# A change to a kernel

A Trainium2 kernel in raw Bass. Each change is traced through the code before it is run; then its result is given, and at the end why.

## The inputs

From the reference program:

~~~python
D_MODEL = 1024
BATCH = 1
SEQ = 512
DEPTH = 1
DEC_BATCH = 8
DEC_SEQ = 4
PAST_LEN = 4096
PAGE_SIZE = 128
MIX_WIDTH = D_MODEL
GROUP_W = MIX_WIDTH // 4
D_FF = 2816
NORM_EPS = 1e-6
A_CONV = 3
A_COLS = 3 * GROUP_W
B_CONV = 31
B_LN_EPS = 1e-5
B_COLS = 2 * GROUP_W
C_HEAD = 64
C_HEADS = GROUP_W // C_HEAD
C_DECAY_LORA = 32
C_A_LORA = 32
C_V_LORA = 16
C_G_LORA = 64
C_GN_EPS = 64e-5
C_COLS = 3 * GROUP_W + C_DECAY_LORA + C_A_LORA + C_G_LORA
POOL_WINDOWS = (2, 4, 8, 16)
POOL_GROUPS = len(POOL_WINDOWS)
POOL_GW = GROUP_W // POOL_GROUPS
POOL_BUF = max(POOL_WINDOWS) - 1
D_COLS = GROUP_W
IN_COLS = A_COLS + B_COLS + C_COLS + D_COLS
kernel_name = 'hymba_style_conv_rwkv7_pool_macaron_decoder_step'
~~~

The reference program's inputs, by name, type and shape:

~~~text
x_prompt: float32 [1, 512, 1024]
x_sample: float32 [8, 4, 1024]
state_conv_a: float32 [1, 8, 2, 256]
state_conv_b: float32 [1, 8, 30, 256]
state_shift_c: float32 [1, 8, 896]
state_wkv_c: float32 [1, 8, 4, 64, 64]
state_pool_d: float32 [1, 8, 15, 256]
ffn1_pre_g: float32 [1, 1024]
ffn1_post_g: float32 [1, 1024]
ffn1_w_gate: float32 [1, 1024, 2816]
ffn1_w_up: float32 [1, 1024, 2816]
ffn1_w_down: float32 [1, 2816, 1024]
mix_pre_g: float32 [1, 1024]
mix_post_g: float32 [1, 1024]
w_in: float32 [1, 1024, 2432]
w_out: float32 [1, 1024, 1024]
a_conv_w: float32 [1, 3, 256]
b_conv_w: float32 [1, 31, 256]
b_conv_b: float32 [1, 256]
b_ln_g: float32 [1, 256]
b_ln_b: float32 [1, 256]
c_mu: float32 [1, 896]
c_w0: float32 [1, 256]
c_w2: float32 [1, 32, 256]
c_a0: float32 [1, 256]
c_a2: float32 [1, 32, 256]
c_g2: float32 [1, 64, 256]
c_v0: float32 [0, 256]
c_v1: float32 [0, 256, 16]
c_v2: float32 [0, 16, 256]
c_k_k: float32 [1, 256]
c_k_a: float32 [1, 256]
c_r_k: float32 [1, 4, 64]
c_ln_g: float32 [1, 256]
c_ln_b: float32 [1, 256]
d_w: float32 [1, 4, 64, 64]
d_scale: float32 [1, 256]
ffn2_pre_g: float32 [1, 1024]
ffn2_post_g: float32 [1, 1024]
ffn2_w_gate: float32 [1, 1024, 2816]
ffn2_w_up: float32 [1, 1024, 2816]
ffn2_w_down: float32 [1, 2816, 1024]
~~~

## The kernel

This version passes the check below. Parts that the changes do not touch are left out, as marked.

~~~python
import numpy as np
from contextlib import ExitStack
import concourse.bass as bass
from concourse import mybir
F32 = mybir.dt.float32
F32R = mybir.dt.float32r
ALU = mybir.AluOpType
ACT = mybir.ActivationFunctionType
MUL, ADD, SUB = ALU.mult, ALU.add, ALU.subtract
P = 128
D = 1024
KD = D // P
NP_, NB, NT = 512, 8, 4
NS = NB * NT
N = NP_ + NS
H = N // 2
HP = NP_ - H
F = 2816
FT = F // P
# ... lines 20 to 28 left out
IN_TILES = (16, 12, 13, 10, 11, 14, 15, 17, 18, 6, 7, 8, 9, 4, 5, 0, 1, 2, 3)
NIN = len(IN_TILES)
# ... lines 31 to 46 left out
LORAW = 256
# ... lines 48 to 81 left out
def program(nc, a, o):
    with ExitStack() as ctx:
        sems = {}
        def S(name):
            if name not in sems:
                sems[name] = ctx.enter_context(nc.semaphore(name))
            return sems[name]
        def sb(name, shape, dt=F32):
            return ctx.enter_context(nc.sbuf_tensor(name, [P] + shape, dt))
        x = sb("x", [KD, N])
        XH = nc.sbuf_base + 31 & ~31
        xh, xl = sb("xh", [KD, N], F32R), sb("xl", [KD, N], F32R)
        RAW, SPL = 2, 4
        raw = sb("raw", [RAW, KD, P])
        WH = nc.sbuf_base + 31 & ~31
        wh, wl = sb("wh", [SPL, KD, P], F32R), sb("wl", [SPL, KD, P], F32R)
        con = sb("con", [NCON])
        par = sb("par", [NPAR])
        lora_w = sb("lora_w", [LORAW])
# ... lines 101 to 104 left out
        st2 = sb("st2", [4, 8])
# ... lines 106 to 133 left out
        kt = at("mix", "kt", [2, N])
# ... lines 135 to 146 left out
        lo, lo2 = lor[:, 0], lor[:, 1]
# ... lines 148 to 199 left out
        ps = ctx.enter_context(nc.psum_tensor("ps", [P, 8, 512], F32))
        def pair(n):
            return ps[:, 2 * n:2 * n + 2, 0:H]
# ... lines 203 to 206 left out
        ident, ones, hb = C_("ident"), C_("ones"), C_("hb")
        hsel = hb.rearrange("p (h c) -> p h c", h=2)[:, :, 0]
# ... lines 209 to 219 left out
        def split_hi(act, u0, i, s, k, skip=0, src=raw):
            loads = (u0 + s) // RAW + 1 - (SKIP % RAW == s % RAW and u0 + s > SKIP)
            act.wait_ge(S(f"w_full{s % RAW}"), i * 32 + 16 * loads)
            act.wait_ge(S("unit_done"), i * 4 + (u0 + s + 1))
# ... lines 224 to 229 left out
        def split_ready(pe, u0, i, s):
            pe.wait_ge(S("w_lo"), i * 4 + (u0 + s + 1 + RAW))
        def unit_done(eng, u0, i, s):
            eng.wait_ge(S("unit_done"), i * 4 + (u0 + s + 1 + SPL))
        def product(pe, out, s, order, right_h, right_l, before=None, opens=True, closes=True, parts=(0, 1)):
            for j in order:
                if before:
                    before(j)
                for left, right in ((wh, right_h), (wh, right_l), (wl, right_h)):
                    first, final = left is wh and right is right_h, left is wl
                    for n in parts:
                        last = pe.matmul(out[:, n], left[:, s, j], right[:, j, n * H:n * H + H], start=first and opens and j == order[0],
                                         stop=final and closes and j == order[-1])
            return last
        def tok(t):
            return slice(128 * t, 128 * t + 128) if t < 4 else slice(N - 128, N)
# ... lines 246 to 261 left out
        def root_act(act):
            act.wait_ge(S("n_first"), 1)
            act.activation(st[:, 1, 0:6], st2[:, 0, 0:6], ACT.Sqrt, scale=1.0 / D, bias=C_("eps", 1)).then_inc(S("n_root"), 1)
        def rb_act(act):
            act.wait_ge(S("n_spread"), 1)
            act.activation(halves(rb[:]), pair(3), ACT.Copy).then_inc(S("n_rb"), 1)
        def stats_dve(dve):
            dve.wait_ge(S("n_sum"), 1)
            dve.tensor_copy(st2[:, 0, 0:6], ps[:, 6, 0:6]).then_inc(S("n_first"), 1)
# ... lines 271 to 293 left out
        def half_root_act(act, n, h, second):
            if second:
                act.wait_ge(S("h_square"), 10 * (n // 2) + 5 * h + 5)
                act.activation(st2[:, 2, trio(h)], st2[:, 0, trio(h)], ACT.Sqrt, scale=1.0 / D, bias=C_("eps", 1)).then_inc(S("n_root"), 1)
# ... lines 298 to 305 left out
        def half_rec_dve(dve, n, h, second):
            root = st2[:, 2, trio(h)] if second else st[:, 1, trio(h)]
            dve.wait_ge(S("n_root"), mark(n, h, second) + 1)
            dve.reciprocal((st2[:, 3] if second else st[:, 2])[:, trio(h)], root).then_inc(S("n_rec"), 1)
        def square_dve(dve, n, h):
# ... lines 311 to 315 left out
            dve.scalar_tensor_tensor(u, ps[:, 2 + h, 3:6], c, r, MUL, MUL).then_inc(S("h_square"), 1)
            dve.wait_ge(S("h_square"), b + 1)
            dve.scalar_tensor_tensor(u, ps[:, 2 + h, 0:3], 2.0, u, MUL, ADD).then_inc(S("h_square"), 1)
# ... lines 319 to 381 left out
        def first_act(act):
            for k in range(KD):
                act.wait_ge(S(f"in_x{k}"), 16)
                act.activation(xh[:, k], x[:, k], ACT.Copy, scale=par_("g0", k)).then_inc(S("n_xh"), 1)
        def first_dve(dve, k):
            dve.wait_ge(S("n_xh"), k + 1)
            dve.scalar_tensor_tensor(xl[:, k], x[:, k], par_("g0", k), xh[:, k].bitcast(F32), MUL, SUB).then_inc(S("n_xl"), 1)
# ... lines 389 to 398 left out
        def high_act(act, n, h, k):
            c = part_of(h)
            act.wait_ge(S("h_x_new"), row(n, h, k) + 1 - KD)
            act.activation(xh[:, k, c], x[:, k, c], ACT.Copy, scale=par_(f"g{n + 1}", k)).then_inc(S("n_xh"), 1)
        def low_dve(dve, n, h, k):
            c = part_of(h)
            dve.wait_ge(S("n_xh"), row(n, h, k) + 1)
            dve.scalar_tensor_tensor(xl[:, k, c], x[:, k, c], par_(f"g{n + 1}", k), xh[:, k, c].bitcast(F32), MUL, SUB
# ... lines 407 to 415 left out
        def last_units_pe(pe, n, u0, first, order, right_h, right_l, free):
            for d in range(4, KD):
                split_ready(pe, u0, 0, first + d)
                free(d)
                product(pe, pair(d - 4), d - 4, order, right_h, right_l, parts=(0,)).then_inc(S("half_done"), 1)
            def second(d, lo, hi):
                return product(pe, pair(d - 4), d - 4, order[lo:hi], right_h, right_l, opens=lo == 0, closes=hi == KD, parts=(1,))
            if n == 5:
                second(4, 0, 5)
                half_sums_pe(pe, n, 0, 0)
                second(4, 5, KD).then_inc(S("unit_done"), 1)
                second(5, 0, 2)
                half_spread_pe(pe, n, 0, 0)
                second(5, 2, KD).then_inc(S("unit_done"), 1)
                second(6, 0, KD).then_inc(S("unit_done"), 1)
                second(7, 0, KD).then_inc(S("unit_done"), 1)
                return
            part = KD if n == 3 else 5
            second(4, 0, KD).then_inc(S("unit_done"), 1)
            last = second(5, 0, part)
            if part == KD:
                last.then_inc(S("unit_done"), 1)
            half_sums_pe(pe, n, 0, 0)
            if part < KD:
                second(5, part, KD).then_inc(S("unit_done"), 1)
# ... lines 441 to 443 left out
            second(6, 2, KD).then_inc(S("unit_done"), 1)
            second(7, 0, KD).then_inc(S("unit_done"), 1)
            half_spread_pe(pe, n, 0, 1)
        def ramp_pe(pe, n, u):
            def come(h, j):
                pe.wait_ge(S("n_xl"), row(n, h, j) + 1)
            pe.wait_ge(S("n_rb"), mark(n, 0, 0) + 1)
            for j in range(KD):
# ... lines 452 to 457 stand in the diff
                    half_sums_pe(pe, n, 1, 0)
                if j == 3:
                    half_sums_pe(pe, n, 1, 1)
                    half_spread_pe(pe, n, 1, 0)
                if j == 4:
                    pe.wait_ge(S("n_rb"), mark(n, 0, 1) + 1)
                    split_ready(pe, u, 0, 3)
                    product(pe, pair(3), 3, range(5), xh, xl, closes=False, parts=(0,))
                if j > 4:
                    product(pe, pair(3), 3, (j,), xh, xl, opens=False, closes=j == KD - 1, parts=(0,))
# ... lines 468 to 470 left out
            for j in range(KD - 2):
                come(1, j)
                for s in range(4):
                    product(pe, pair(s), s, (j,), xh, xl, opens=j == 0, closes=False, parts=(1,))
            for s in range(4):
                product(pe, pair(s), s, (KD - 2, KD - 1), xh, xl, None if s else lambda j: come(1, j), opens=False, parts=(1,)
                        ).then_inc(S("unit_done"), 1)
# ... lines 478 to 544 left out
        def final_dve(dve, leave_half):
# ... lines 546 to 550 left out
            def final_update(h, k):
                dve.wait_ge(S("n_spread"), mark(5, h) + 1)
                dve.scalar_tensor_tensor(tb3[:, k % 3, part_of(h)], f[:, k, part_of(h)], par_("g5", k), ps[:, 4 + h, 0:H], MUL, MUL
# ... lines 554 to 621 left out
        def fast_pool(pool, q, g):
            f0, nf = GROUPS[g]
            with pool.Fori(0, nf // 2) as i:
                for s in range(2):
                    n = 16 * q + f0 - FAST0 + s
                    gate, up = fast_raw(s, 0), fast_raw(s, 1)
# ... lines 628 to 631 left out
                    pool.tensor_tensor(sum_(1), sum_(0), gate[:, 0:4], SUB).then_inc(S("f_sum"), 1)
                    pool.wait_ge(S("f_lo"), i * 10 + (5 * n + 9))
                    pool.tensor_tensor(sum_(2), gate[:, 0:4], up[:, 0:4], SUB).then_inc(S("f_sum"), 1)
                    pool.wait_ge(S("f_sum"), i * 8 + (16 * q + 16 + 4 * n + 2))
                    pool.tensor_tensor(sum_(3), gate[:, 4:8], sum_(1), SUB).then_inc(S("f_sum"), 1)
        def fast_hi(act, q, g, i, s, k, u=None):
# ... lines 638 to 643 left out
            if u is not None:
                act.wait_ge(S("unit_done"), SPL + u - 4 + (1, 2, 2, 3, 4)[k])
            act.activation(left_to(wh, k), left_of(s, k), ACT.Copy).then_inc(S("f_hi"), 1)
        def fast_lo(dve, q, g, i, s, k):
            n = 16 * q + GROUPS[g][0] - FAST0 + s
            dve.wait_ge(S("f_hi"), i * 10 + (5 * n + k + 1))
            dve.tensor_tensor(left_to(wl, k), left_of(s, k), left_to(wh, k).bitcast(F32), SUB).then_inc(S("f_lo"), 1)
        def fast_pe(pe, q, g, i, s, dn):
            f0 = GROUPS[g][0]
            n = 16 * q + f0 - FAST0 + s
            pe.wait_ge(S("h_mul"), i * 2 + (FT * q + f0 + s + 1))
# ... lines 655 to 672 left out
        def fast_copy(act, q, g, i, s, k):
# ... lines 674 to 676 left out
            if k == 0:
                act.wait_ge(S("h_mul"), i * 2 + (FT * q + f0 + s + 1))
            if k == 3:
                act.wait_ge(S("h_lo"), i * 2 + (FT * q + f0 + s + 1))
# ... lines 681 to 687 left out
        def fast_gate(dve, q, g, i, s):
            n = 16 * q + GROUPS[g][0] - FAST0 + s
            dve.wait_ge(S("f_copy"), i * 8 + (4 * n + 4))
            dve.tensor_tensor(h32[:, s % 2, H:N], h32[:, s % 2, H:N], five[s % 2][:], ADD).then_inc(S("f_part"), 1)
            dve.wait_ge(S("f_done"), i * 14 + (7 * (n + 1) + 6))
            dve.tensor_tensor(silu[:, s % 2, H:N], fast_bank(s, 1), silu[:, s % 2, H:N], ADD).then_inc(S("gate"), 1)
        def fast_hidden(dve, q, g, i, s):
            f0 = GROUPS[g][0]
            n = 16 * q + f0 - FAST0 + s
            dve.wait_ge(S("silu"), i * 2 + (FT * q + f0 + s + 1))
# ... lines 698 to 700 left out
            dve.wait_ge(S("h_lo"), i * 2 + (FT * q + f0 + s + 1))
            dve.tensor_tensor(h32[:, s % 2, 0:H], silu[:, s % 2, 0:H], fast_bank(s, 0), MUL).then_inc(S("h_mul"), 1)
# ... lines 703 to 705 left out
        def fast_hidden_hi(act, q, g, i, s):
            act.wait_ge(S("h_mul"), i * 2 + (FT * q + GROUPS[g][0] + s + 1 + 2))
            act.activation(hidden_row(hh, i, s), h32[:, s % 2], ACT.Copy).then_inc(S("h_hi"), 1)
        def fast_hidden_lo(dve, q, g, i, s):
            dve.wait_ge(S("h_hi"), i * 2 + (FT * q + GROUPS[g][0] + s + 1))
            dve.tensor_tensor(hidden_row(hl, i, s), h32[:, s % 2], hidden_row(hh, i, s).bitcast(F32), SUB).then_inc(S("h_lo"), 1)
# ... lines 712 to 737 left out
        def slots_free(act, q, g, s):
            f0, nf = GROUPS[g]
            act.wait_ge(S("f_done"), 7 * (16 * q + f0 - FAST0 + nf) + (2, 4, 6, 7)[s])
            act.wait_ge(S("h_mul"), FT * q + f0 + nf - 1 + 1)
# ... lines 742 to 802 left out
        def rows_hi_act(act, q, k, u):
            act.wait_ge(S("q_row"), 8 * q + 4 + k + 1)
            act.wait_ge(S("unit_done"), SPL + u)
            act.activation(xh[:, k, 0:H], qb[:, 0, 0:H], ACT.Copy)
            act.activation(xh[:, 4 + k], qb[:, 1], ACT.Copy).then_inc(S("q_act"), 1)
        def rows_lo_dve(dve, q, k):
            dve.wait_ge(S("q_act"), 8 * q + 4 + k + 1)
            dve.tensor_tensor(xl[:, k, 0:H], qb[:, 0, 0:H], xh[:, k, 0:H].bitcast(F32), SUB)
            dve.tensor_tensor(xl[:, 4 + k], qb[:, 1], xh[:, 4 + k].bitcast(F32), SUB).then_inc(S("q_lo"), 1)
        def ffn_pool(pool, q, u0):
            done = S("f_sum")
            for k in range(4):
# ... lines 815 to 817 left out
                b11, b12, b21, b22 = qb[:, 0, 0:H], qb[:, 0, H:N], qb[:, 1, 0:H], qb[:, 1, H:N]
# ... lines 819 to 824 left out
            pool.wait_ge(S("unit_done"), SPL + u0 + 2 * GROUPS[0][1])
            for g in (1, 2):
                fast_pool(pool, q, g)
        def ffn_sp(sp, q, u0, begun=0):
            u = u0
            for g, (f0, nf) in enumerate(GROUPS):
                if g:
                    fast_sp(sp, q, g, u)
                    sp.wait_ge(S("f_lo"), 10 + 5 * (16 * q + f0 - FAST0 + nf - 1))
                    for s in range(2):
                        to = raw2[:, s, 0:nf, :].rearrange("p k n -> p (k n)")
                        sp.dma_start(to, a[f"w_d{q}_{g}"][s]).then_inc(S(f"w_full{s}"), 16)
                    sp.wait_ge(S("f_lo"), 10 + 5 * (16 * q + f0 - FAST0 + nf))
                    for s in range(2, KD):
                        load(sp, u, 0, s, a[f"w_d{q}_{g}"][s], nf)
# ... lines 840 to 845 left out
                with sp.Fori(0, 2) as i:
                    for s in range(4):
                        load(sp, u, i, s, a[f"w_d{q}_{g}"][bass.ds(i * 4 + s, 1)].rearrange("a p n -> p (a n)"), nf)
                u += KD
        def ffn_pe(pe, q, u0, n):
# ... lines 851 to 853 left out
            for s in range(0 if q else 4):
                split_ready(pe, u, 0, s)
                if s == 3:
                    pe.wait_ge(S("n_rb"), 1)
                if s == 2:
                    product(pe, pair(s), s, range(KD // 2), xh, xl, closes=False)
                    spread_root_pe(pe)
                    product(pe, pair(s), s, range(KD // 2, KD), xh, xl, opens=False).then_inc(S("unit_done"), 1)
                    continue
                product(pe, pair(s), s, range(KD), xh, xl, input_ready if s == 0 else None).then_inc(S("unit_done"), 1)
                if s == 1:
                    pe.wait_ge(S("in_con"), 48)
                    sums_pe(pe)
            for g, (f0, nf) in enumerate(GROUPS):
                if g:
                    with pe.Fori(0, nf // 2) as i:
# ... lines 870 to 875 stand in the diff
                            pe.wait_ge(S("h_mul"), i * 2 + (FT * q + f0 + s // 2 + 1))
                            pe.wait_ge(S("d_out"), 20 * q + dn + s + 1)
                            product(pe, pair(s), s, range(KD), xh, xl).then_inc(S("unit_done"), 1)
                    u += 2 * nf
                def hidden_ready(j):
                    pe.wait_ge(S("h_lo"), FT * q + f0 + j + 1 + 2)
                def down_free(d):
                    pe.wait_ge(S("d_out"), 20 * q + dn + d + 1)
                if g == 2:
                    for s in range(4):
                        split_ready(pe, u, 0, s)
                        pe.wait_ge(S("h_mul"), FT * q + f0 + nf + 2 - (s < 2))
                        down_free(s)
                        product(pe, pair(s), s, range(nf), hh, hl, hidden_ready if s == 0 else None
                                ).then_inc(S("unit_done"), 1)
                    last_units_pe(pe, 4 * q + 1, u, 0, range(nf), hh, hl, down_free)
                    continue
                with pe.Fori(0, 2) as i:
                    for s in range(4):
                        split_ready(pe, u, i, s)
                        pe.wait_ge(S("h_mul"), FT * q + f0 + nf + 2 - (s < 2))
                        pe.wait_ge(S("d_out"), i * 4 + (20 * q + dn + s + 1))
                        product(pe, pair(s), s, range(nf), hh, hl, hidden_ready if s == 0 else None
                                ).then_inc(S("unit_done"), 1)
                u += KD
                dn += KD
        def silu_act(act, q, i, f0, s):
            act.wait_ge(S("gate"), i * 2 + (FT * q + f0 + s + 1))
            act.activation(silu[:, s % 2], silu[:, s % 2], ACT.Silu).then_inc(S("silu"), 1)
        def hidden_dve(dve, q, u, i, f0, s):
            unit_done(dve, u, i, 2 * s)
            dve.wait_ge(S("h_mul"), i * 2 + (FT * q + f0 + s + 1))
            if q:
                dve.wait_ge(S("n_rb"), mark(3, 1, 1) + 1)
            else:
                dve.wait_ge(S("n_rb"), 1)
            dve.tensor_tensor(halves(silu[:, s % 2]), pair(2 * (s % 2)), halves(rb[:]), MUL).then_inc(S("gate"), 1)
            unit_done(dve, u, i, 2 * s + 1)
            dve.wait_ge(S("silu"), i * 2 + (FT * q + f0 + s + 1))
            dve.wait_ge(S("h_lo"), i * 2 + (FT * q + f0 + s + 1))
            dve.tensor_tensor(halves(h32[:, s % 2]), halves(silu[:, s % 2]), pair(2 * (s % 2) + 1), MUL
                              ).then_inc(S("h_mul"), 1)
            hidden_split_dve(dve, q, i, f0, s)
        def hidden_split_dve(dve, q, i, f0, s):
            dve.wait_ge(S("h_mul"), i * 2 + (FT * q + f0 + s + 1 + 2))
            j = bass.ds(i * 2 + s, 1) if not isinstance(i, int) else slice(2 * i + s, 2 * i + s + 1)
            one = "p a n -> p (a n)"
            dve.tensor_copy(hh[:, j].rearrange(one), h32[:, s % 2]).then_inc(S("h_hi"), 1)
            dve.wait_ge(S("h_hi"), i * 2 + (FT * q + f0 + s + 1))
            dve.tensor_tensor(hl[:, j].rearrange(one), h32[:, s % 2], hh[:, j].rearrange(one).bitcast(F32), SUB
                              ).then_inc(S("h_lo"), 1)
        def down_dve(dve, q, u, g, d, n):
            if g == 2 and d >= 2:
                squares_dve(dve, n, d - 1)
            unit_done(dve, u, 0, d)
            if g == 0:
                dve.tensor_tensor(halves(f[:, d]), pair(d % 4), halves(rb[:]), MUL).then_inc(S("d_out"), 1)
            else:
                dve.wait_ge(S("d_out"), 20 * q + 4 + KD * (g - 1) + d + 1)
                dve.tensor_tensor(halves(f[:, d]), pair(d % 4), halves(f[:, d]), ADD).then_inc(S("d_out"), 1)
# ... lines 936 to 942 left out
        def ffn_act(act, q, u0, n):
# ... lines 944 to 947 left out
            for g, (f0, nf) in enumerate(GROUPS):
                if g:
                    fast_act(act, q, g, u)
                    if g == 2:
                        act.activation(st2[:, 1, 6:7], ones[:, 0:1], ACT.Sqrt)
# ... lines 953 to 958 left out
                    u += KD
                    continue
                for s in range(0 if q == 0 else 4, 4):
                    if s > 1:
                        split_hi(act, u, 0, s, KD)
                    if s == 3:
                        root_act(act)
                        rb_act(act)
                if q:
                    split_hi(act, u + 4, 0, 0, KD)
                silu_act(act, q, 0, f0, 0)
                for s in range(1 if q else 0, 2 * nf - 4):
                    split_hi(act, u + 4, s // 4, s % 4, KD)
                    if s % 2:
                        silu_act(act, q, s // 4, f0, 1 + s % 4 // 2)
                        sums_hi_act(act, q, s // 2)
                u += 2 * nf
                for s in range(KD):
# ... lines 977 to 982 left out
        def ffn_dve(dve, q, u0, n):
# ... lines 984 to 987 left out
            for g, (f0, nf) in enumerate(GROUPS):
# ... lines 989 to 991 left out
                        split_lo(dve, u, 0, s, nf)
                        down_dve(dve, q, u, g, s - 4, n)
                    u += KD
                    continue
                for s in range(0 if q == 0 else 4, 4):
                    if s > 1:
                        split_lo(dve, u, 0, s, KD)
                    if s == 3:
                        stats_dve(dve)
                if q:
                    split_lo(dve, u + 4, 0, 0, KD)
                hidden_dve(dve, q, u, 0, f0, 0)
                if q:
                    rows_mul_dve(dve, q, 0, False)
                for s in range(1 if q else 0, 2 * nf - 4):
                    split_lo(dve, u + 4, s // 4, s % 4, KD)
                    if s % 2:
                        hidden_dve(dve, q, u, s // 4, f0, 1 + s % 4 // 2)
                        sums_lo_dve(dve, q, s // 2)
                    else:
                        rows_mul_dve(dve, q, s // 2, False)
                u += 2 * nf
                for s in range(KD):
                    split_lo(dve, u, 0, s, nf)
                    if s == 1:
                        hidden_dve(dve, q, u - 2 * nf, 0, f0, nf - 1)
# ... lines 1018 to 1025 left out
            def leave_half(h, d):
                if h:
                    unit_done(dve, u - KD, 0, d)
# ... lines 1029 to 1032 left out
                dve.tensor_tensor(f[:, d, c], ps[:, 2 * (d - 4) + h, 0:H], f[:, d, c], ADD).then_inc(S("f_half"), 1)
# ... lines 1034 to 1037 left out
        def in_pair(m):
            return m if m < 4 else m % 2
        OUT_D, OUT_A = 5, 4
        OUT0 = NIN + 1
        def in_out(eng, m):
            eng.wait_ge(S("in_dve"), m + 1)
# ... lines 1044 to 1047 left out
        def pieces(dst, m, at_, pad):
            src = pair(in_pair(m))
            return ((dst[:, pad:pad + H], src[:, 0], rb[:, 0:H]), (dst[:, pad + H:pad + NP_], src[:, 1, 0:HP], rb[:, H:NP_]),
                    (steps(dst, at_, pad), comp(src[:, 1, HP:H]), comp(rb[:, NP_:N])))
# ... lines 1052 to 1058 left out
        def mixer_sp(sp):
            for m in range(NIN):
# ... lines 1061 to 1064 left out
                if m == DD1 + 4:
                    sp.wait_ge(S("so"), 1)
                    sp.dma_start(o["o_shift"], so[:, 0:7 * (1 + NB)].rearrange("p (i c) -> p i c", i=7)).then_inc(S("out_d"), 16)
                    in_out(sp, DD1)
# ... lines 1069 to 1110 left out
        def mixer_pool(pool):
# ... lines 1112 to 1135 left out
            pool.wait_ge(S("lora"), 6)
# ... lines 1137 to 1208 left out
        def rows(c):
# ... lines 1210 to 1344 left out
        def chain_act(act, t, hop):
            k = t % 2
            two = "p (a b) -> p a b"
            if hop in ("in0", "in1"):
                c = int(hop[2])
                act.wait_ge(S("c_injob"), 2 * t + c + 1)
                act.activation(rhs[rows(c)], ps[rows(c), 4 + k, 0:256].rearrange(two, a=2), ACT.Copy).then_inc(S("c_in"), 1)
            if hop in ("u0", "u1"):
                c = int(hop[1])
                act.wait_ge(S("c_ujob"), 2 * t + c + 1)
                act.activation(uv[rows(c), k, :, c], ps[rows(c), 4 + k, 256:512].rearrange(two, a=2), ACT.Copy).then_inc(S("c_u"), 1)
# ... lines 1356 to 1363 left out
            if hop == "y":
                act.wait_ge(S("c_yjob"), t + 1)
                act.activation(yc[:, :, P * t:P * t + P], ps[:, 7, 0:256].rearrange(two, a=2), ACT.Copy).then_inc(S("y_out"), 1)
# ... lines 1367 to 1532 left out
        def q_act(act, step):
            if step == "b_silu":
                for p in range(2):
                    act.wait_ge(S("b_norm"), p + 1)
                    act.activation(yb[:, p], yb[:, p], ACT.Silu, bias=par_("bn", p)).then_inc(S("b_y"), 1)
            if step == "y0":
                unit_done(act, MIX0, 0, NIN - 1)
                in_out(act, NIN - 1)
# ... lines 1541 to 1568 left out
        def spread_samples(pool, n, rows, src):
            sel = con[rows, CCOL["bsel"]:CCOL["bsel"] + 8].unsqueeze(2).to_broadcast([NS, NB, C])
            return pool.tensor_tensor(ex[n][rows].rearrange("p (b c) -> p b c", c=C), src.unsqueeze(1).to_broadcast([NS, NB, C]), sel, MUL)
        def q_pool(pool, step, do):
            if step == "q0":
                pool.wait_ge(S("q0"), 2)
                for n in range(4):
                    p, h = divmod(n, 2)
                    do(spread_samples(pool, n, slice(NS, 2 * NS), qbkv[NS:2 * NS, p, 0, C * h:C * h + C]))
            if step == "q8":
                for n in range(4):
                    p, h = divmod(n, 2)
                    pool.wait_ge(S("q8"), p + 1)
                    do(spread_samples(pool, n, slice(0, NS), qtu[0:NS, p, C * h:C * h + C]))
                    pool.sem_inc(S("ex"), 1)
        def q_dve(dve, step):
# ... lines 1585 to 1588 left out
            for p in range(2):
                if step in ("q1", "q2"):
                    h = int(step[1]) - 1
                    wait_q(dve, 1 + h, p)
                    mask = C_("smask", 64, rows=NS).rearrange("p (k c) -> p k c", k=2)
# ... lines 1594 to 1603 left out
                if step == "q4":
                    wait_q(dve, 4, p)
                    idb = C_("ident", NS, rows=NS).unsqueeze(1).to_broadcast([NS, 2, NS])
# ... lines 1607 to 1629 left out
            if step == "b_mean":
                dve.wait_ge(S("b_mean"), 1)
                for p in range(2):
                    dve.scalar_tensor_tensor(halves(yb[:, p]), pair(1 - side(("b", 0))), -1.0 / G, halves(yb[:, p]), MUL, ADD).then_inc(S("b_cen"), 1)
# ... lines 1634 to 1636 left out
        Y_ORDER = (0, 1, 6, 7, 2, 3, 4, 5)
        y32 = (ya[:, 0], ya[:, 1], yb[:, 0], yb[:, 1], mixf[:, 4], mixf[:, 5], yd[:, 0], yd[:, 1])
        def split_y_hi(act, n):
            act.activation(xh[:, Y_ORDER[n]], y32[Y_ORDER[n]], ACT.Copy).then_inc(S("y_hi"), 1)
        def split_y_lo(dve, n):
            dve.wait_ge(S("y_hi"), n + 1)
            k = Y_ORDER[n]
# ... lines 1644 to 1674 stand in the diff
                        spread_pe(pe, 4 + 2 * p, 5 + 2 * p, p).then_inc(S("kk_spread"), 1)
                if m == 10:
                    for p in range(2):
                        pe.wait_ge(S("kk"), p + 1)
                        pe.wait_ge(S("rk"), p + 1)
                        for n in range(2):
                            last = pe.matmul((A, B)[p][:, n], hb, bo[:, p, n * H:n * H + H], start=True, stop=True)
                        last.then_inc(S("bo_sum"), 1)
                if m == 17:
                    pe.wait_ge(S("bonus"), 2)
                    for p in range(2):
                        pe.wait_ge(S("diff"), p + 1)
                        for n in range(2):
                            last = pe.matmul((A, B)[p][:, n], dwbd[:, p], yd[:, p, n * H:n * H + H], start=True, stop=True)
                        last.then_inc(S("d_map"), 1)
            in_out(pe, NIN - 2)
# ... lines 1691 to 1699 left out
            def part(m, order):
                product(pe, pair(m), (OUT0 + m) % 4, order, xh, xl, y_ready, opens=order[0] == Y_ORDER[0], closes=False)
            chain_pe(pe, 3, "in0")
            freed_all(pe, 0)
            split_ready(pe, MIX0, 0, OUT0)
# ... lines 1705 to 1716 left out
            split_ready(pe, MIX0, 0, OUT0 + 1)
# ... lines 1718 to 1720 left out
            for p in range(2):
                for n in range(2):
                    last = pe.matmul(pair(2 + p)[:, n], hb, yc[:, p, n * H:n * H + H], start=True, stop=True)
# ... lines 1724 to 1726 left out
            for p in range(2):
                for t in range(5):
                    c = (p * 5 + t) * 2
                    last = pe.matmul(ps[:, 4, c:c + 2], kt[:, p, tok(t)], hsel, start=True, stop=True)
# ... lines 1731 to 1737 left out
            for m in range(2):
                product(pe, pair(m), (OUT0 + m) % 4, late, xh, xl, y_ready, opens=False).then_inc(S("unit_done"), 1)
            for m in range(2, 4):
                split_ready(pe, MIX0, 0, OUT0 + m)
                product(pe, pair(m), (OUT0 + m) % 4, Y_ORDER, xh, xl).then_inc(S("unit_done"), 1)
            def out_free(m):
                pe.wait_ge(S("o_out"), m - 3)
            last_units_pe(pe, 3, MIX0, OUT0, Y_ORDER, xh, xl, out_free)
        def spread_pe(pe, big, small, p):
            for t in range(5):
                out, right = (ps[:, big, tok(t)], ident) if t < 4 else (ps[:, small, 0:NS], ident[:, P - NS:P])
# ... lines 1749 to 1752 left out
        def mixer_act(act):
            for m in range(3, NIN + 2):
# ... lines 1755 to 1757 left out
                if m >= 6:
                    split_hi(act, MIX0, 0, m if m < NIN else m + 1, KD, skip=m == NIN - 1)
                if m - 2 in (BG0, BG1):
                    in_out(act, m - 2)
                    act.activation(yb[:, m - 2 - BG0], yb[:, m - 2 - BG0], ACT.Sigmoid).then_inc(S("b_gate"), 1)
                if m == 19:
                    for p in range(2):
                        act.wait_ge(S("d_map"), p + 1)
                        act.activation(halves(yd[:, p]), pair(2 + p), ACT.Copy, scale=par_("ds", p)).then_inc(S("d_out_y"), 1)
                if m == 3:
                    act.wait_ge(S("xm"), 1)
                    act.activation(lo2[0:32], lo[0:32], ACT.Tanh)
                    act.activation(lo2[64:P], lo[64:P], ACT.Sigmoid).then_inc(S("lo2"), 1)
                if m == 5:
                    for p in range(2):
                        act.wait_ge(S("lora"), p + 1)
                        act.activation(halves(bt[:, p]), pair(2 + p), ACT.Sigmoid, bias=par_("w0", p)).then_inc(S("lora_out"), 1)
                if m == 6:
                    for p in range(2):
                        act.wait_ge(S("lora"), 2 + p + 1)
                        act.activation(halves(bh[:, p]), pair(2 + p), ACT.Sigmoid, bias=par_("a0", p)).then_inc(S("lora_out"), 1)
                if m == 7:
                    for p in range(2):
                        act.wait_ge(S("lora"), 4 + p + 1)
                        act.activation(halves(gg[:, p]), pair(2 + p), ACT.Copy).then_inc(S("lora_out"), 1)
# ... lines 1783 to 1789 stand in the diff
                    p = m - 9
                    act.wait_ge(S("dsum"), p + 1)
                    act.activation(pend[:, p, 0:NC_], ll[:, p, 0:NP_].rearrange("p (k c) -> p k c", c=C)[:, :, C - 1], ACT.Exp, scale=-CD)
                    act.activation(pend[:, p, NC_:], comp(ll[:, p, DT])[:, :, NT - 1], ACT.Exp, scale=-CD)
                    act.activation(kt[:, p], ll[:, p], ACT.Exp, scale=CD)
                    act.activation(bt[:, p], bt[:, p], ACT.Exp, scale=-CD)
# ... lines 1796 to 1808 left out
            for p in range(2):
                act.wait_ge(S("c_cen"), p + 1)
                act.activation(kt[:, p], yc[:, p], ACT.Square).then_inc(S("c_sq"), 1)
            act.wait_ge(S("c_sum"), 1)
            act.activation(st[:, 1, 0:20], ps[:, 4, 0:20], ACT.Sqrt, scale=1.0 / C, bias=C_("eps", 1, 2)).then_inc(S("c_root"), 1)
# ... lines 1814 to 1826 left out
        def mixer_dve(dve):
# ... lines 1828 to 1833 left out
            def fill(count):
                nonlocal taps
                for _ in range(count):
# ... lines 1837 to 1850 left out
            def shifted(n):
                j, w = C_TILE[n], n % 2
                dst = {LORA: lo, K0: kp[:, 0], K1: kp[:, 1], R0: ar[:, 0, 1], R1: ar[:, 1, 1], V0: v[:, 0], V1: v[:, 1]}[n]
                row, t_ = pc[:, j], tmp2[:, w]
                four = row[:, 513:].rearrange("p (b c) -> p b c", c=5)
                in_out(dve, n)
# ... lines 1857 to 1864 left out
            def pool_means():
                dve.wait_ge(S("pool_d"), 4)
                for g in range(4):
                    i, rows = g // 2, slice(64 * (g % 2), 64 * (g % 2) + 64)
                    s_ = (d1, d2)[g % 2][rows, i]
                    z, w = db[rows, i], con[rows, CCOL["wcol"] + i:CCOL["wcol"] + i + 1]
                    cnt = con[rows, CCOL["cnt"] + 16 * i:CCOL["cnt"] + 16 * i + 16]
                    dve.scalar_tensor_tensor(yd[rows, i, 16:NP_], s_[:, 31:527], w, z[:, 31:527], MUL, SUB)
                    dve.scalar_tensor_tensor(comp(yd[rows, i, DT]), steps(s_, 527, 15), w, steps(z, 527, 15), MUL, SUB)
                    do(dve.tensor_tensor(yd[rows, i, 0:16], s_[:, 15:31], cnt, MUL))
                    last = dve.tensor_tensor(yd[rows, i, 0:16], yd[rows, i, 0:16], z[:, 15:31], SUB)
# ... lines 1876 to 1879 left out
            def leave(n):
                unit_done(dve, MIX0, 0, n)
# ... lines 1882 to 1890 left out
                elif n in (AH0, AH1):
                    parts = pieces(ub[:, n - AH0], n, 514, 2)
                    in_out(dve, AC0 + n - AH0)
# ... lines 1894 to 1896 left out
                    parts = tuple((dst, dst, r) for dst, _, r in parts)
                elif n in (AB0, AB1):
                    ya_ = halves(ya[:, n - AB0])
                    do(dve.tensor_tensor(ya_, pair(in_pair(n)), ya_, MUL))
                    parts = ((ya_, ya_, halves(rb[:])),)
                else:
                    parts = ((halves(yb[:, n - BG0]), pair(in_pair(n)), halves(rb[:])),)
# ... lines 1904 to 1907 left out
            for m in range(2, NIN + 2):
                if m >= 6:
                    split_lo(dve, MIX0, 0, m if m < NIN else m + 1, KD, skip=m == NIN - 1)
# ... lines 1911 to 1931 left out
                if n in (AH0, AH1):
                    i = n - AH0
                    in_out(dve, n)
# ... lines 1935 to 1949 left out
                if m == 7:
                    for p in range(2):
                        dve.wait_ge(S("lora_out"), p + 1)
# ... lines 1953 to 1956 left out
                                          l1[:, :, C - 1:C].to_broadcast([P, NC_, C]), l1, SUB)
                        dve.tensor_tensor(comp(kh[:, p, DT]), l2[:, :, NT - 1:NT].to_broadcast([P, NB, NT]), l2, SUB
                                          ).then_inc(S("dsum"), 1)
                if m == 8:
                    for p in range(2):
                        dve.wait_ge(S("lora_out"), 4)
                        dve.wait_ge(S("xm"), 7)
# ... lines 1964 to 1969 stand in the diff
                    dve.reciprocal(st[:, 2, 0:20], st[:, 1, 0:20]).then_inc(S("kk_rec"), 1)
                if m == 10:
                    for p in range(2):
                        dve.wait_ge(S("kk_spread"), p + 1)
                        dve.tensor_tensor(ar[:, p, 0, 0:NP_], ps[:, 4 + 2 * p], ar[:, p, 0, 0:NP_], MUL)
                        dve.tensor_tensor(ar[:, p, 0, DT], ps[:, 5 + 2 * p, 0:NS], ar[:, p, 0, DT], MUL).then_inc(S("kk"), 1)
                        dve.wait_ge(S("kk"), p + 1)
                        do(dve.scalar_tensor_tensor(bh[:, p], ar[:, p, 0], -1.0, bh[:, p], MUL, MUL))
                if m == 12:
                    for p in range(2):
                        dve.wait_ge(S("bo_sum"), p + 1)
                        dve.tensor_tensor(halves(bo[:, p]), pair(2 + p), halves(v[:, p]), MUL).then_inc(S("bonus"), 1)
# ... lines 1982 to 1986 left out
                if m == 13:
                    for of, factor in ((sk, kt), (hk, kh)):
# ... lines 1989 to 2001 left out
                if m >= 15:
                    fill(2 if m < 17 else 3 if m < NIN + 1 else 0)
# ... lines 2004 to 2008 left out
            for p in range(2):
                dve.wait_ge(S("c_mean"), p + 1)
                dve.scalar_tensor_tensor(halves(yc[:, p]), pair(2 + p), -1.0 / C, halves(yc[:, p]), MUL, ADD).then_inc(S("c_cen"), 1)
# ... lines 2012 to 2015 left out
            for p in range(2):
                g = par_("cg", p)
                dve.wait_ge(S("c_spread"), p + 1)
                dve.scalar_tensor_tensor(yc[:, p, 0:NP_], ps[:, 4 + 2 * p], g, yc[:, p, 0:NP_], MUL, MUL)
                dve.scalar_tensor_tensor(yc[:, p, DT], ps[:, 5 + 2 * p, 0:NS], g, yc[:, p, DT], MUL, MUL).then_inc(S("c_norm"), 1)
# ... lines 2021 to 2025 left out
            for m in range(4):
# ... lines 2027 to 2030 left out
                unit_done(dve, MIX0, 0, OUT0 + m)
                dve.tensor_copy(halves(f[:, m]), pair(m)).then_inc(S("o_out"), 1)
# ... lines 2033 to 2037 left out
            def leave_half(h, d):
                if h:
                    unit_done(dve, MIX0, 0, OUT0 + d)
                else:
                    dve.wait_ge(S("half_done"), 4 + d - 3)
                dve.tensor_copy(f[:, d, part_of(h)], ps[:, 2 * (d - 4) + h, 0:H]).then_inc(S("f_half"), 1)
            hand_over_dve(dve, 3, FFN2, leave_half)
        @block.sync
        def _(sp):
# ... lines 2047 to 2066 left out
        def _(pe):
            pe.sem_inc(S("unit_done"), SPL)
# ... lines 2069 to 2076 left out
        def _(pool):
# ... lines 2078 to 2082 left out
        def _(act):
# ... lines 2084 to 2090 left out
            act.dma_start(lora_w[:], a["lora"]).then_inc(S("in_con"), 16)
# ... lines 2092 to 2103 left out
        def _(dve):
            dve.sem_inc(S("w_lo"), RAW)
            dve.sem_inc(S("h_mul"), 2)
            dve.sem_inc(S("h_lo"), 2)
# ... lines 2108 to 2121 left out
def pack(inp):
# ... lines 2123 to 2130 left out
        for g, (f0, nf) in enumerate(GROUPS):
# ... lines 2132 to 2134 left out
    rows = {"g0": "ffn1_pre_g", "g1": "ffn1_post_g", "g2": "mix_pre_g", "g3": "mix_post_g", "g4": "ffn2_pre_g",
# ... lines 2136 to 2157 left out
def unpack(r):
    y = r["y"].transpose(1, 0, 2).reshape(D, N).T
    out = [y[:NP_].reshape(1, NP_, D), y[NP_:].reshape(NB, NT, D)]
    def rows(v, n):
# ... lines 2162 to 2180 left out
~~~

## The check

Each version is built for the chip and then run in the instruction-level simulator with its race detector on. The run must end, and the outputs must be finite and agree with the reference within bounds. A version can fail by a data race, a semaphore race, a deadlock, NaN or inf, wrong values, a read of memory that it has not written, or a refusal by the build. The simulator fills memory that was never written with NaN and refuses most reads of bytes that still belong to an earlier tile.

## Change 1, to the kernel above

~~~diff
--- before.py
+++ after.py
@@ -452,6 +452,9 @@
                 come(0, j)
                 for s in range(3):
                     if j == 0:
+                        if n == 1 and s == 2:
+                            for _ in range(12):
+                                pe.matmul(pair(s)[:, 0], wh[:, 1, 0], xh[:, 0, 0:H], start=True, stop=True)
                         split_ready(pe, u, 0, s)
                     product(pe, pair(s), s, (j,), xh, xl, opens=j == 0, closes=j == KD - 1, parts=(0,))
                 if j == 2:
@@ -870,6 +873,10 @@
                         for s in range(2):
                             fast_pe(pe, q, g, i, s, dn)
                 else:
+                    if q:
+                        split_ready(pe, u, 1, 0)
+                        for _ in range(14):
+                            pe.matmul(ps[:, 7, H:512], wh[:, 0, 0], xh[:, 0, 0:512 - H], start=True, stop=True)
                     with pe.Fori(1, nf // 2) as i:
                         for s in range(4):
                             split_ready(pe, u, i, s)
@@ -1644,31 +1651,39 @@
             dve.tensor_tensor(xl[:, k], y32[k], xh[:, k].bitcast(F32), SUB).then_inc(S("y_lo"), 1)
         def mixer_pe(pe):
             A, B = pair(2), pair(3)
+            def lora_pe(k, p, n):
+                rows = (slice(0, 32), slice(32, 64), slice(64, P))[k]
+                if p + n == 0:
+                    in_out(pe, 3)
+                    pe.wait_ge(S("lo2"), 1)
+                if k and n == 0:
+                    pe.wait_ge(S("lora_out"), 2 * k - 1 + p)
+                last = pe.matmul((A, B)[p][:, n], lora_w[rows, P * p:P * p + P], (lo if k == 1 else lo2)[rows, n * H:n * H + H],
+                                 start=True, stop=True)
+                if n:
+                    last.then_inc(S("lora"), 1)
+            def keys_sum_pe(t):
+                if t == 0:
+                    pe.wait_ge(S("lora_out"), 5)
+                    pe.wait_ge(S("kk_sq"), 2)
+                for p in range(2):
+                    c = (p * 5 + t) * 2
+                    last = pe.matmul(ps[:, 4, c:c + 2], kt[:, p, tok(t)], hsel, start=True, stop=True)
+                if t == 4:
+                    last.then_inc(S("kk_sum"), 1)
+            def between(m):
+                def before(j):
+                    if m in (5, 6, 7) and j % 2:
+                        lora_pe(m - 5, j // 4, j // 2 % 2)
+                    if m == 8 and j > 2:
+                        keys_sum_pe(j - 3)
+                return before
             ramp_pe(pe, 1, MIX0)
             for m in range(4, NIN):
                 split_ready(pe, MIX0, 0, m)
                 in_out(pe, {4: 0, 5: 1}.get(m, m - 2))
-                product(pe, pair(in_pair(m)), m % 4, range(KD), xh, xl).then_inc(S("unit_done"), 2 if m == NIN - 1 else 1)
-                if m in (4, 5, 6):
-                    rows = (slice(0, 32), slice(32, 64), slice(64, P))[m - 4]
-                    in_out(pe, 3)
-                    for p in range(2):
-                        pe.wait_ge(S("lo2"), 1)
-                        if m > 4:
-                            pe.wait_ge(S("lora_out"), 2 * (m - 4) - 1 + p)
-                        for n in range(2):
-                            last = pe.matmul((A, B)[p][:, n], lora_w[rows, P * p:P * p + P],
-                                             (lo if m == 5 else lo2)[rows, n * H:n * H + H], start=True, stop=True)
-                        last.then_inc(S("lora"), 1)
-                if m == 7:
-                    pe.wait_ge(S("lora_out"), 5)
-                    pe.wait_ge(S("kk_sq"), 2)
-                    for p in range(2):
-                        for t in range(5):
-                            c = (p * 5 + t) * 2
-                            last = pe.matmul(ps[:, 4, c:c + 2], kt[:, p, tok(t)], hsel, start=True, stop=True)
-                    last.then_inc(S("kk_sum"), 1)
-                if m == 8:
+                product(pe, pair(in_pair(m)), m % 4, range(KD), xh, xl, between(m)).then_inc(S("unit_done"), 2 if m == NIN - 1 else 1)
+                if m == 9:
                     pe.wait_ge(S("kk_rec"), 1)
                     pe.wait_ge(S("lora_out"), 6)
                     for p in range(2):
@@ -1783,7 +1798,7 @@
                     for p in range(2):
                         act.wait_ge(S("kkraw"), p + 1)
                         act.activation(kt[:, p], ar[:, p, 0], ACT.Square).then_inc(S("kk_sq"), 1)
-                if m == 8:
+                if m == 9:
                     act.wait_ge(S("kk_max"), 1)
                     act.activation(st[:, 1, 0:20], st[:, 0, 0:20], ACT.Sqrt).then_inc(S("kk_root"), 1)
                 if m in (9, 10):
@@ -1964,6 +1979,7 @@
                         do(dve.tensor_scalar(tmp2[:, p], bh[:, p], par_("ka", p), onemka[:, p:p + 1], MUL, ADD))
                         do(dve.tensor_tensor(kp[:, p], kp[:, p], tmp2[:, p], MUL))
                         dve.scalar_tensor_tensor(bo[:, p], ar[:, p, 1], par_("rk", p), kp[:, p], MUL, MUL).then_inc(S("rk"), 1)
+                if m == 9:
                     dve.wait_ge(S("kk_sum"), 1)
                     dve.tensor_scalar(st[:, 0, 0:20], ps[:, 4, 0:20], 1e-24, None, ALU.max).then_inc(S("kk_max"), 1)
                     dve.wait_ge(S("kk_root"), 1)
~~~

### Trace

1. The diff, in order.
 - Hunk 1: `ramp_pe`, only `n == 1, j == 0, s == 2`: twelve matmuls into `pair(2)[:, 0]` (bank 4, columns 0:272) from `wh[:, 1, 0]` and `xh[:, 0, 0:H]`, before `split_ready(pe, u, 0, 2)`.
 - Hunk 2: `ffn_pe`, group 0, `q` = 1: `split_ready(pe, u, 1, 0)`, then fourteen matmuls into `ps[:, 7, H:512]` (bank 7, columns 272:512) from `wh[:, 0, 0]` and 240 columns of `xh[:, 0]`.
 - Hunk 3: the lora matmuls move from after units 4, 5, 6 into units 5, 6, 7. The keys' sums move into unit 8. The `kk_spread` block moves from m = 8 to m = 9.
 - Hunk 4: ACT's `kk_root` moves to m = 9.
 - Hunk 5: DVE's `kk_sum`, `kk_max`, `kk_root`, `kk_rec` sequence moves to m = 9.

2. Hunk 1, operands. H = 544/2 = 272, within one bank. `wh[:, 1, 0]` was covered by `split_ready(pe, u, 0, 1)` one trip of `s` earlier. `xh[:, 0, 0:H]` is covered by `come(0, 0)`, which waits for `n_xl`, itself raised after `n_xh`. Both are F32R, as in `product`. Slot 1 cannot be refilled meanwhile: `split_hi` for the next unit there waits for this unit's `unit_done`, raised later on PE.

3. Hunk 1, bank 4. Could the earlier tenant still be read? An earlier tenant was the FFN1 unit d = 6, half 0, read by `leave_half` from `ps[:, 2 * (d - 4) + h]` = bank 4. The ramp starts with `pe.wait_ge(S("n_rb"), mark(n, 0, 0) + 1)`. The helper bodies between are partly left out, but a normalisation of half 0 needs all rows of that half, d = 6 included. The real product for s = 2 then opens bank 4 with `start=True` on the same engine, and the Trainium skill's PSUM page says matmuls complete in program order. The dummy values are therefore overwritten before anyone reads them.

4. Hunk 3, banks. `between(5)` acts at j = 1, 3, 5, 7, giving (p, n) = (0,0), (0,1), (1,0), (1,1). These write banks 4, 5, 6, 7. The open products use `in_pair(5)` = 1, `in_pair(6)` = 0, `in_pair(7)` = 1, so banks 0 to 3. A `start=True` in banks 4 to 7 clears no bits of the open groups. At m = 8 the sums are in bank 4 and the product in `pair(0)`.

5. Hunk 3, the waits carried over. For k = 1 the waits are `lora_out` >= 1, 2. For k = 2 they are 3, 4: `2 * k - 1 + p`, as before with k = m - 4. `lo2` and `in_out(pe, 3)` stand at the first matmul. `lora` rises at n = 1 for each p, six in all, matching `pool.wait_ge(S("lora"), 6)`. The keys' sums retain `lora_out` >= 5, which is ACT's copy out of `pair(2)` (bank 4), and `kk_sq` >= 2.

6. Deadlock in hunk 3? ACT at m = 5 waits `lora` 1, 2, which unit 5 now supplies. Unit 5's weight split lies outside the `m >= 6` branch, so ACT's stop does not starve it. At m = 6 ACT issues `split_hi` for unit 6 first, then waits for `lora` 3, 4. Unit 6 needs that split and `lora_out` 1, 2, both already given. Unit 7 repeats the pattern: ACT splits 7 before waiting 5, 6. For unit 8, ACT passes m = 7 (`lora` 6, then the `kk_sq` loop, which the line numbers place in the m == 7 block), then splits 8. PE in unit 8 meets `kk_sq` already supplied. No cycle shows.

7. Hunks 4 and 5. DVE at m = 9 runs `split_lo` for unit 9, which needs ACT's `split_hi` at the head of its m = 9. It then waits `kk_sum` from unit 8. ACT after that split waits `kk_max`, and DVE waits `kk_root`: no cycle. PE runs unit 9 with split 9 available, then waits `kk_rec`. DVE at m = 10 waits `kk_spread`, and PE at m = 10 waits `kk` from it.

8. Is `kt` overwritten too early? ACT at m = 9 does `act.activation(kt[:, p], ll[:, p], ACT.Exp, scale=CD)`. In ACT's queue `kk_root` comes first, and it waits `kk_max`, which follows `kk_sum`, PE's last read of `kt`. The order holds.

9. Hunk 2, inputs. `split_ready(pe, u, 1, 0)` asks for the same count as the loop's first trip, unit u + 4. Its split requires only unit u finished, and the ramp has finished u to u + 3. So no deadlock, and slot 0 is written. Refill of slot 0 waits for u + 4, later on PE.

10. Hunk 2, bank 7. The ramp's last product, s = 3, part 1, leaves live data in `pair(3)[:, 1]`, bank 7, columns 0:272. The new `start=True` clears bits but no data, and the group is closed, so values survive. Who reads bank 7, and when? `hidden_dve` for s = 1 reads `pair(2 * (s % 2) + 1)` = `pair(3)`, banks 6 and 7, after `unit_done(dve, u, i, 2 * s + 1)`, that is unit u + 3. PE raises that count before the fourteen dummies.

11. Does `split_ready` order the read ahead? With q = 1 DVE does `split_lo(dve, u + 4, 0, 0, KD)` before `hidden_dve(dve, q, u, 0, f0, 0)`, and only at s = 1 does it reach `hidden_dve(..., 1)`. So w_lo for u + 4 says nothing of the bank 7 read. In the other direction DVE's waits before that read include `unit_done` for u + 3, `silu`, `h_lo`, and the splits of u + 4, u + 5. None needs PE past the dummies; the next increment after them is that of unit u + 4. The loop's `h_mul` wait stands after the dummies.

12. So PE writes of bank 7 and DVE's read of the same bank, on all quadrants, have no order. The bytes are disjoint: 272:512 against 0:272. The Trainium skill's PSUM page states that two engines on one bank and quadrant collide even at disjoint columns, and tells authors to guard by bank, not by address. In time, DVE first performs the whole of tile 0's work (product with `rb`, Silu, product, split), so the dummies may well end before the read; no wait guarantees it.

13. Weighing. Hunks 1, 3, 4 and 5 keep their waits and close. The only open place is bank 7 in hunk 2: harmless by bytes, unordered by bank. A detector that works by bank and by ordering would report it; one that asks for overlap in time, or compares bytes, may let it by. The forecast leans to the unordered bank access, with considerable doubt.

Verdict before the run: it fails with a data race (chance of passing: 47 in 100).

### Result

The version failed with a data race.

~~~text
PsumBankConflict: PSUM bank conflict (core 0): DVE READ(ps) and the earlier PE WRITE(ps) both use PSUM bank 7, partitions 0-31, and nothing orders them: the earlier instruction is PE instruction #5437 and engine DVE is only synchronized with PE instructions through #5423.
Prior Instruction I-5385 :  PE Matmult out=[dt.float32@ps_set+3856:[[4096, 128], [1, 240]]] in=[dt.float32r@xh_set:[[4352, 128], [1, 240]], dt.float32r@wh_set:[[4096, 128], [1, 128]]] start_tensor_calc=True stop_tensor_calc=True tile_size=(128, 128) tile_position=(0, 0) 
Current Instruction I-10929 : DVE TensorTensor wait:S[h_lo]>=24 out=[dt.float32@h32_53_set+544:[[1088, 128], [1, 544]]] in=[dt.float32@silu_52_set+544:[[1088, 128], [1, 544]], dt.float32@ps_set+3072:[[4096, 128], [512, 2], [1, 272]]] op=AluOpType.mult  update:S[h_mul]++1
~~~

## Trying a fix

Steps 10 to 12 found this fault: PE #5437, at `ps_set+3856` (7 * 512 + 272), is the fourteenth filler, unordered with tile 1's DVE read of `pair(3)`. The fillers need an already released bank: bank 0, after `gate` counts tile 0's read, while Silu still follows.

~~~diff
--- before.py
+++ after.py
@@ -876,6 +876,7 @@
                     if q:
                         split_ready(pe, u, 1, 0)
+                        pe.wait_ge(S("gate"), FT * q + f0 + 1)
                         for _ in range(14):
-                            pe.matmul(ps[:, 7, H:512], wh[:, 0, 0], xh[:, 0, 0:512 - H], start=True, stop=True)
+                            pe.matmul(ps[:, 0, H:512], wh[:, 0, 0], xh[:, 0, 0:512 - H], start=True, stop=True)
                     with pe.Fori(1, nf // 2) as i:
                         for s in range(4):
~~~

`gate` at 23 is raised by the DVE instruction that reads `pair(0)` for tile 0, so bank 0 is released before the fillers. The next `gate` increment is on DVE too, behind the counted one. The loop's `h_mul` wait already needs that gate, so no new cycle arises. Unit u + 4 reopens bank 0 on PE. Hunk 1 and the mixer ran before the reported point; the risk left is a left-out reader of bank 0 or a later fault. Chance of passing: 90 in 100.

The patched version passed the check.

The pass confirms that the fillers in bank 0, behind the `gate` wait, conflict with no reader; it was not run on a chip. The patch cures the fault by moving the writes to bank 0 and ordering them after that bank's pending read. It gives up filling between `split_ready` and that gate, so those matmuls can no longer overlap tile 0's first product on DVE. Bank 1 is released by the same read, so the same argument covers it; that was not run. The count of 23 takes `f0` as 0 from the left-out `GROUPS`; the message's `S[h_lo]>=24` bears that out. Hunks 1, 3, 4 and 5 were not tested alone.

## Why change 1 failed

The rule that decides is the one on the Trainium skill's PSUM page: two engines are to be kept apart by bank and quadrant, so disjoint columns of one bank do not excuse an unordered pair.

Before the change, PE's next write to bank 7 was the loop's product at s = 3. It stands behind the `h_mul` wait for 26, a count that tile 1's read of `pair(3)` itself raises.

On a chip a collision needs the two accesses at the same time. No line forbids that, but DVE does tile 0's work first, so actual harm is not run and unclear.

The trace in hindsight. Steps 10 to 12 decided it: the reader, its wait for unit u + 3, and the bank rule hold. Two steps are loosely false. Step 8 calls the keys' sums "PE's last read of `kt`", yet later matmuls read `kt[:, p, tok(t)]` again after ACT writes `Square` into `kt`; the sums are only the last read before the `Exp` overwrite. Step 12 lists Silu in DVE's work on tile 0, but ACT performs it in `silu_act` and DVE waits for `silu`.

Step 13's doubt is settled: this check goes by ordering and bank, with no regard to disjoint bytes. Step 3 inferred the half-0 normalisation without the left-out helper bodies, and step 6 inferred from line positions that the `kk_sq` loop belongs to m == 7. The patched version, which passed, keeps those hunks unchanged.

To carry over. When filler matmuls are added to keep PE busy, check every bank they write against the accesses of other engines still pending there on the same quadrants: an access released by an increment issued before the fillers is unordered with them even in disjoint columns, unless PE first waits for a count that shows that access complete (as one raised by it or by a later compute instruction of its engine does), or the access also waits for a count that shows the fillers complete.
